# A change to a kernel

A Trainium2 kernel in raw Bass. Each change is traced through the code before it is run; then its result is given, and at the end why.

## The inputs

From the reference program:

~~~python
D_MODEL = 1024
BATCH = 1
SEQ = 1024
DEPTH = 1
MIX_WIDTH = D_MODEL // 2
HG_KEY_DIM = 128
HG_HEADS = MIX_WIDTH // HG_KEY_DIM
HG_VAL_DIM = MIX_WIDTH // HG_HEADS
HG_KEY_WIDTH = HG_HEADS * HG_KEY_DIM
HG_WIDTH = HG_HEADS * HG_VAL_DIM
HG_CHUNK = 64
DIFF_HEAD_DIM = 64
DIFF_HEADS = MIX_WIDTH // (2 * DIFF_HEAD_DIM)
DIFF_QK_WIDTH = DIFF_HEADS * 2 * DIFF_HEAD_DIM
DIFF_V_WIDTH = DIFF_HEADS * 2 * DIFF_HEAD_DIM
Q_BLOCK = 128
IN_WIDTH = 2 * HG_KEY_WIDTH + 2 * HG_WIDTH + 2 * DIFF_QK_WIDTH + 2 * DIFF_V_WIDTH + 2 * D_MODEL
RMS_EPS = 1e-6
kernel_name = "hybrid_hgrn2_diffattn_gated_block"
_drawn_inputs = setup_inputs
def setup_inputs(seed: int = 0) -> dict:
    key = jax.random.key(seed)
    ks = jax.random.split(key, 20)
    f32 = jnp.float32
    n = lambda k, shape, s: jax.random.normal(k, shape, f32) * s
    return {
        "x": n(ks[0], (BATCH, SEQ, D_MODEL), 1.0),
        "c": n(ks[1], (BATCH, D_MODEL), 1.0),
        "w_ada": n(ks[2], (DEPTH, D_MODEL, 3 * D_MODEL), D_MODEL ** -0.5),
        "b_ada": n(ks[3], (DEPTH, 3 * D_MODEL), 0.01),
        "g_pre": 1.0 + n(ks[4], (DEPTH, D_MODEL), 0.02),
        "g_post": 1.0 + n(ks[5], (DEPTH, D_MODEL), 0.02),
        "w_in": n(ks[6], (DEPTH, D_MODEL, IN_WIDTH), D_MODEL ** -0.5),
        "lb_logits": n(ks[7], (DEPTH + 1, HG_KEY_WIDTH), 0.5),
        "hg_norm_gain": 1.0 + n(ks[8], (DEPTH, HG_WIDTH), 0.02),
        "lambda_q1": n(ks[9], (DEPTH, DIFF_HEAD_DIM), 0.1),
        "lambda_k1": n(ks[10], (DEPTH, DIFF_HEAD_DIM), 0.1),
        "lambda_q2": n(ks[11], (DEPTH, DIFF_HEAD_DIM), 0.1),
        "lambda_k2": n(ks[12], (DEPTH, DIFF_HEAD_DIM), 0.1),
        "diff_norm_gain": 1.0 + n(ks[13], (DEPTH, DIFF_V_WIDTH), 0.02),
        "w_branch_a": n(ks[14], (DEPTH, HG_WIDTH, D_MODEL), HG_WIDTH ** -0.5),
        "w_branch_b": n(ks[15], (DEPTH, DIFF_V_WIDTH, D_MODEL), DIFF_V_WIDTH ** -0.5),
        "w_out": n(ks[16], (DEPTH, D_MODEL, D_MODEL), D_MODEL ** -0.5),
    }
def setup_inputs(seed=0):
    import zlib
    import numpy as np
    out = dict(_drawn_inputs(seed))
    spreads = {}
    factors = {'b_ada': 3.826,
     'g_pre': 3.243,
     'g_post': 13.595,
     'hg_norm_gain': 31.342,
     'lambda_q1': 27.691,
     'lambda_k1': 41.558,
     'lambda_k2': 37.352,
     'diff_norm_gain': 38.007,
     'lambda_q2': 8.0}
    for name, (base, spread) in spreads.items():
        noise = np.random.default_rng([zlib.crc32(name.encode()), seed]).standard_normal(out[name].shape)
        drawn = base * np.exp(spread * noise) if base else spread * noise
        out[name] = __import__('jax').numpy.asarray(drawn.astype(out[name].dtype))
    for name, factor in factors.items():
        out[name] = (out[name] * factor).astype(out[name].dtype)
    return out
~~~

## The kernel

This version passes the check below. Parts that the changes do not touch are left out, as marked.

~~~python
from contextlib import ExitStack
import numpy as np
import concourse.bass as bass
from concourse import mybir
ALU = mybir.AluOpType
ACT = mybir.ActivationFunctionType
AX_X = mybir.AxisListType.X
F32 = mybir.dt.float32
F32R = mybir.dt.float32r
I32 = mybir.dt.int32
P = 128
D = 1024
S = 1024
KT = D // P
NT = S // P
HALF = 512
HEADS = 4
# ... lines 18 to 32 left out
GROUPS = 4 * (HEADS + 2)
PROD = 7
STEPS = GROUPS * PROD
ROUND = 4 * PROD
PAIRS_OUT = NT // 2
END = STEPS + PAIRS_OUT * PROD
M1, M2, M6, M5, M7, M3, M4 = range(PROD)
# ... lines 40 to 48 left out
def use(n):
    return n - 6
def slot(v):
    return v % 4 if v < 8 else (v - 8) % 3
def ring_at(v):
    return v - 3 if v < 11 else v - 2
def high_on_act(g):
    return g >= 2
def act_highs(v):
    return v - use(2 * PROD)
def pool_highs(v):
    return v
def act_reads(n):
# ... lines 62 to 68 stand in the diff
QK_AT = [2, 7, 12, 17, 22, 27, 32, 36]
EXP_AT = [4, 9, 14, 19, 24, 29, 34, 37]
COMB_AT = [6, 11, 16, 21, 26, 31, 35, 39]
# ... lines 72 to 77 left out
F_AT = (10, 13)
LEV_AT = [18, 23, 28, 32, 37, 41, 45, 48]
VT_AT, KT_AT, ST_AT, O_AT, SSA_AT = (21, 26), (50, 51), (53, 54), (56, 57), (61, 63)
# ... lines 81 to 88 stand in the diff
    out = []
    for h in range(HEADS):
        s = m - ROUND_SLOTS * (h + 1)
# ... lines 92 to 99 left out
    for h in range(HEADS):
        s = m - ROUND_SLOTS * h
        if s in LEV_AT:
            out.append(("lev", h, LEV_AT.index(s)))
# ... lines 104 to 120 left out
    return before(u, [k for k, e in BANK_Y.items() if e == "act"])
def y_dve(u):
    return before(u, [k for k, e in BANK_Y.items() if e == "dve"])
# ... lines 124 to 131 left out
def build(nc, x, c, w_ada, b_ada, g_pre, g_post, w_in, lb_logits, hg_norm_gain, lambda_q1, lambda_k1,
          lambda_q2, lambda_k2, diff_norm_gain, w_branch_a, w_branch_b, w_out, out):
    ctx = ExitStack()
    with ctx:
        BLOCK = 4096
        START = SCRATCH + 128
        def block_at(name, at, n=1, dt=F32, shape=None):
            return nc.alloc_sbuf_tensor_at(name, shape or [P, int(n * 1024)], dt, offset=START + int(at * BLOCK))
        b_hi = [block_at(f"b_hi{m}", 4 * m, 2, F32R) for m in range(PROD)]
        b_lo = [block_at(f"b_lo{m}", 4 * m + 2, 2, F32R) for m in range(PROD)]
        b_raw = [block_at(f"b_raw{m}", 4 * m + 2, 2) for m in range(PROD)]
# ... lines 143 to 149 left out
        xq = [[block_at(f"xq{kh}{th}", 44 + 4 * kh + 2 * th, 2) for th in range(2)] for kh in range(2)]
# ... lines 151 to 188 left out
        wb_raw = [block_at(f"wb_raw{z}", 28 + z / 2, 0.5) for z in range(2)]
        wb_hi = [block_at(f"wb_hi{z}", 29 + z / 2, 0.5, F32R) for z in range(2)]
# ... lines 191 to 197 stand in the diff
        rows_o = [[block_at(f"rows_o{z}{j}", 36 + 2 * z + j) for j in range(2)] for z in range(2)]
        res = [block_at(f"res{n}", 40 + n) for n in range(4)]
# ... lines 200 to 219 left out
        mod_b, mod_1, mod_s = col(KT), col(KT), col(KT)
# ... lines 221 to 223 left out
        ss_x, r_x = col(NT), col(NT)
# ... lines 225 to 234 left out
        def sem(name):
            return ctx.enter_context(nc.semaphore(name))
# ... lines 237 to 248 left out
        s_rsq = sem("s_rsq")
        s_xna, s_xnb = sem("s_xna"), sem("s_xnb")
        s_xtr = sem("s_xtr")
        s_xt = sem("s_xt")
        s_acc = sem("s_acc")
        s_modp = sem("s_modp")
        s_mod = sem("s_mod")
        s_lb = sem("s_lb")
# ... lines 257 to 262 stand in the diff
        s_wq = [[sem(f"s_wq{z}_{m}") for m in range(4)] for z in range(2)]
        s_whi = sem("s_whi")
        s_whj = sem("s_whj")
        s_wsum = sem("s_wsum")
        s_wlo = sem("s_wlo")
        s_first = sem("s_first")
        s_proj = sem("s_proj")
# ... lines 270 to 276 left out
        s_unit = {n: sem("s_u_" + n) for n in ("ssa", "pv", "tr", "ssb", "vt", "lev", "kt", "dvt", "st", "o", "br", "qk")}
# ... lines 278 to 300 left out
        s_ysum = sem("s_ysum")
# ... lines 302 to 314 left out
        s_dsum = sem("s_dsum")
# ... lines 316 to 328 left out
        def part(t, n):
            return t[:, n * HALF:(n + 1) * HALF]
# ... lines 331 to 335 left out
        def y_tile(j, kh, t):
            v = y_all[:, :].rearrange("p (k n) -> p k n", k=KT)
            return v[:, 4 * kh:4 * kh + 4, (t + 4 * j) * P:(t + 4 * j + 1) * P]
        def in_four(t):
            return t.rearrange("p (k n) -> p k n", k=4)
# ... lines 341 to 349 left out
        def _(sp_):
            def load_w(g):
                for m in range(4):
                    j, kh = divmod(m, 2)
                    name, n = tile_of(g, j)
                    base = BASE[name] + P * n
                    sp_.dma_start(w_raw[g % 2][m][:, :].rearrange("p (k n) -> p k n", k=4),
                                  w_in_v[:, 4 * kh:4 * kh + 4, base:base + P]).then_inc(s_wq[g % 2][m], 16)
# ... lines 358 to 364 left out
            def load_half(g, kh):
                for j in range(2):
                    name, n = tile_of(g, j)
                    base = BASE[name] + P * n
                    sp_.dma_start(w_raw[g][2 * j + kh][:, :].rearrange("p (k n) -> p k n", k=4),
                                  w_in_v[:, 4 * kh:4 * kh + 4, base:base + P]).then_inc(s_wq[g][2 * j + kh], 16)
            w_mod = w_ada[0, :, 0:2 * D].rearrange("k (z f) -> k z f", z=2)
            def load_x(t):
                sp_.dma_start(x_in[:, t * D:(t + 1) * D], x_v[t * P:(t + 1) * P, :]).then_inc(s_xl[t], 16)
            def load_ada(p, kk):
# ... lines 375 to 389 stand in the diff
            sp_.wait_ge(s_acc, KT)
            for kk in range(KT):
                load_ada(2, kk)
            for half in range(2):
                load_half(half, 1)
            for n, t in enumerate((lambda_q1, lambda_k1, lambda_q2, lambda_k2)):
                sp_.dma_start(lam_in[:, n, :], t.to_broadcast([P, 64])).then_inc(s_lam, 16)
            for g in range(2, GROUPS):
                sp_.wait_ge(s_wlo, 6 if g == 2 else use(PROD * (g - 1)))
# ... lines 399 to 464 left out
        def _(pool):
# ... lines 466 to 482 left out
            def combine(dst, a, b, op):
                if sums[0]:
                    pool.wait_ge(s_wsum, sums[0])
                pool.tensor_tensor(dst[:, :], a[:, :], b[:, :], op).then_inc(s_wsum, 1)
# ... lines 487 to 494 stand in the diff
                if high_on_act(g):
                    pool.wait_ge(s_whj, act_highs(v) + 1)
                else:
                    pool.wait_ge(s_whi, pool_highs(v) + 1)
                pool.tensor_tensor(w_lo[slot(v)][:, :], raw[:, :], w_hi[slot(v)][:, :].bitcast(F32),
                                   ALU.subtract).then_inc(s_wlo, 1)
            def split(v, g, raw):
                if not high_on_act(g):
                    high(v, raw)
                low(v, g, raw)
            def first_sum(g):
                for e in (0, 2):
                    pool.wait_ge(s_wq[g % 2][e], 16 * (g // 2 + 1))
                combine(w_raw[g % 2][2], w_raw[g % 2][0], w_raw[g % 2][2], ALU.subtract)
            def weights(g, m):
                a11, a12, a21, a22 = w_raw[g % 2]
# ... lines 511 to 519 left out
                elif m == M6:
                    s2 = w_sum[slot(v)]
# ... lines 522 to 535 left out
            for v in range(8):
                kh, j = divmod(v, 4)
                ring_free(v)
                pool.wait_ge(s_wq[j // 2][2 * (j % 2) + kh], 16)
# ... lines 540 to 546 left out
            def wb_low(m):
# ... lines 548 to 551 left out
                pool.tensor_tensor(wb_lo[z][:, :], wb_raw[z][:, :], wb_hi[z][:, :].bitcast(F32),
                                   ALU.subtract).then_inc(s_wblo, 1)
            for m in range(2 * KT):
                wb_low(m)
            def combine_y(dst, a, b, op):
                pool.wait_ge(s_wsum, sums[0])
                pool.tensor_tensor(dst, a, b, op).then_inc(s_wsum, 1)
                sums[0] += 1
                pool.wait_ge(s_wsum, sums[0])
            def low_y(v, raw):
                ring_free(v)
# ... lines 563 to 590 stand in the diff
                low_y(v + M3, a12)
                low_y(v + M4, a22)
        @block.tensor
        def _(pe):
            def unit(u):
# ... lines 596 to 604 left out
                if name == "qk":
                    i = n
                    pe.wait_ge(s_pja, act_reads(at_product(h, 2, M4)))
                    pe.wait_ge(s_pjd, dve_reads(at_product(h, 3, M3)))
# ... lines 609 to 701 left out
            def mod_columns(p):
                a, b = PIECES[p]
                pe.wait_ge(s_acc, KT * (p + 1))
                if p:
                    pe.wait_ge(s_mod, p)
                for z in range(2):
                    for e in range(a, b):
                        c0 = 2 * P * a + z * P * (b - a) + P * (e - a)
                        last = pe.matmul(mod_bank[:, KT * z + e:KT * z + e + 1], acc[:, c0:c0 + P], ones[:, 0:1],
                                         start=True, stop=True)
                last.then_inc(s_modp, 1)
# ... lines 713 to 729 left out
            for kk in range(4):
                pe.wait_ge(s_bl, kk + 1)
                for j in range(4):
                    if kk == 0:
                        pe.wait_ge(s_wlo, j + 1)
# ... lines 735 to 737 left out
                        if j == 3:
                            pe.wait_ge(s_xt, 4)
                    first_product(j, 0, 0, kk)
                if kk == 0:
                    mod_columns(1)
# ... lines 743 to 747 left out
            for kk in range(4):
                pe.wait_ge(s_bl, 4 + kk + 1)
                for j in range(2):
                    if kk == 0:
                        pe.wait_ge(s_xt, KT + j + 1)
                    last = first_product(j, 0, 1, kk)
# ... lines 754 to 767 stand in the diff
                pe.wait_ge(s_wlo, 5 + j)
                for kk in range(4):
# ... lines 770 to 772 left out
                last.then_inc(s_proj if th else s_first, 1)
            for n in range(16):
# ... lines 775 to 778 left out
                if n % 8 == 0:
                    pe.wait_ge(s_wlo, 5 + j)
                last = first_product(j, 1, th, kk)
                if kk == 3:
                    last.then_inc(s_proj if th else s_first, 1)
            def product(n, half):
                g, m = divmod(n, PROD)
                v = use(n)
                if half == 0:
# ... lines 788 to 793 left out
                    pe.wait_ge(s_wlo, v + 1)
# ... lines 795 to 842 left out
            for n in range(4 * KT):
                branch(n)
                if n == 16:
                    pe.wait_ge(s_pja, act_reads(STEPS - 1))
                    pe.wait_ge(s_pjd, dve_reads(STEPS - 1))
# ... lines 848 to 855 left out
        def _(act):
# ... lines 857 to 861 left out
            def square(t):
                act.wait_ge(s_xl[t], 16)
                if t:
                    act.wait_ge(s_ssx, t)
                act.activation(sq_x[:, :], x_in[:, t * D:(t + 1) * D], ACT.Square,
                               accum_out=ss_x[:, t:t + 1]).then_inc(s_ssx, 1)
            def root(half):
                act.wait_ge(s_rx, half + 1)
                r = r_x[:, 4 * half:4 * half + 4]
# ... lines 871 to 877 stand in the diff
                act.activation(part(xq[kk // 4][half], kk % 4), xt_bank[n], ACT.Copy).then_inc(s_xt, 1)
            HI_OF = ((M1, M7), (M2, M3))
            def x_out_affine(e):
                th, kk = divmod(e, 4)
                n = KT * th + kk
                act.wait_ge(s_xtr, n + 1)
# ... lines 884 to 893 stand in the diff
            square(0)
            square(1)
# ... lines 896 to 899 left out
            act.activation(one_less_lb, lb_diff, ACT.Sigmoid, scale=-1.0).then_inc(s_sigc, 1)
            square(2)
            square(3)
            root(0)
            act.wait_ge(s_rsq, 1)
            for t in range(4):
                scale_x(t)
# ... lines 907 to 921 stand in the diff
                x_out_affine(e)
# ... lines 923 to 929 stand in the diff
                    act.wait_ge(s_proj, 5 + j)
                else:
                    act.wait_ge(s_first, j + 1)
                act.activation(part((f, q, stage, gate_a)[j], th), first_banks[j][th], ACT.Copy).then_inc(s_pja, 1)
            def sum_high(m, raw):
                act.activation(b_hi[m][:, :], raw[:, :], ACT.Copy).then_inc(s_bhi[m], 1)
            def event(n):
# ... lines 937 to 940 left out
                act.wait_ge(s_proj, use(n) + 1)
                bank = pj[n % 2]
                if m == M1:
                    if g > 2:
                        act.wait_ge(s_pjd, dve_reads(n - PROD + M7 - M1))
                    act.activation(snap_a[:, :], bank[:, :], ACT.Copy).then_inc(s_pja, 1)
                elif m == M6:
                    if g > 2:
                        act.wait_ge(s_pjd, dve_reads(n - PROD + M3 - M6))
                    act.activation(snap_b[:, :], bank[:, :], ACT.Copy).then_inc(s_pja, 1)
                elif m == M5:
                    act.wait_ge(s_pjd, dve_reads(n + M2 - M5))
                    act.activation(snap_a[:, :], bank[:, :], ACT.Copy).then_inc(s_pja, 1)
                elif g >= GROUPS:
                    t = g - GROUPS
                    act.wait_ge(s_ysum, 2 * KT)
# ... lines 957 to 985 left out
            def forget(r, half):
# ... lines 987 to 1003 left out
                act.activation(part(f, half), part(f, half), ACT.Identity, scale=one_less_lb[:, r:r + 1],
                               bias=lb[:, r:r + 1]).then_inc(s_f, 1)
# ... lines 1006 to 1011 left out
            def weight_high(n):
                g, m = divmod(n, PROD)
                a11, a12, a21, a22 = w_raw[g % 2]
# ... lines 1015 to 1025 left out
                raw = {M1: a11, M2: a12, M6: w_sum[slot(v)], M5: a11, M7: a21, M3: a12, M4: a22}[m]
                act.activation(w_hi[slot(v)][:, :], raw[:, :], ACT.Copy).then_inc(s_whj, 1)
            def exps(h, i):
# ... lines 1029 to 1033 left out
                for m in range(2):
# ... lines 1035 to 1039 left out
                    act.activation(dst[:, 0:w], sp[:, m, 0:w], ACT.Exp, bias=nm[:, 2 * (i % 2) + m:2 * (i % 2) + m + 1],
                                   scale=0.125, accum_out=den[:, 2 * (i % 2) + m:2 * (i % 2) + m + 1]).then_inc(s_exp, 1)
            def unit(u):
# ... lines 1043 to 1063 left out
                elif name == "kt":
                    act.wait_ge(s_unit["kt"], 2 * h + n + 1)
                    act.activation(part(kt, n), by[:, :], ACT.Copy).then_inc(s_ya, 1)
                elif name == "o":
                    act.wait_ge(s_unit["o"], 2 * h + n + 1)
                    if n == 0 and h:
                        act.wait_ge(s_kept[0], 16 * h)
                    act.activation(part(oa, n), by[:, :], ACT.Copy).then_inc(s_ya, 1)
                elif name == "ssa":
                    act.wait_ge(s_unit["ssa"], 2 * h + n + 1)
                    act.activation(part(rms, n), by[:, :], ACT.Copy, scale=UP * RS / P, bias=EPS * RS).then_inc(s_ya, 1)
                elif name == "ssb":
                    act.wait_ge(s_unit["ssb"], 2 * h + n + 1)
                    if n:
                        act.wait_ge(s_obh, 2 * h + 1)
                    act.activation(sig[:, :], bx[:, :], ACT.Copy, scale=UP * RS / P, bias=EPS * RS).then_inc(s_xa, 1)
            def o_high(b):
                act.wait_ge(s_or[b], 16 * HEADS)
                act.wait_ge(s_proj, use(STEPS - PROD + (M2 if b == 0 else M7)) + 1)
                for h in range(HEADS):
                    act.activation(o_hi[b][:, h * S:(h + 1) * S], o_raw[b][h][:, :], ACT.Copy).then_inc(s_ohi[b], 1)
            def wb_high(m):
                z = m % 2
                act.wait_ge(s_wb[z], 16 * (m // 2 + 1))
                if m >= 2:
                    act.wait_ge(s_unit["br"], 2 * (m - 1))
# ... lines 1090 to 1095 stand in the diff
                n, z = divmod(m, 2)
                for h, e in attention(m, ROOTB_AT):
# ... lines 1098 to 1103 left out
                if z == 0 and 2 * PROD <= n + 2 < STEPS and high_on_act((n + 2) // PROD):
# ... lines 1105 to 1108 left out
                for h, e in recurrence(m, GATEA_AT, GATEA_0):
# ... lines 1110 to 1112 left out
                    elif e == 0:
                        act.wait_ge(s_pjd, dve_reads(at_product(h, 1, M7)))
                        gate_sig(gate_a, 1)
                    else:
                        act.wait_ge(s_pja, act_reads(at_product(h, 1, M4)))
                        gate_sig(gate_a, 0)
                for h, e in attention(m, GATEB_AT):
                    if h and e == 0:
                        act.wait_ge(s_obh, 2 * h)
                    if e == 0:
                        act.wait_ge(s_pjd, dve_reads(at_product(h, 3, M7)))
                        gate_sig(gate_b, 1)
                    else:
                        act.wait_ge(s_pja, act_reads(at_product(h, 3, M4)))
# ... lines 1127 to 1130 left out
                if z == 1 and x == 0 and g > 4 * (HEADS + 1):
                    for p, j, half in ((M2, 0, 0), (M7, 1, 1), (M3, 0, 1)):
                        merge_gate(g - 1, p, j, half)
                if z == 1 and x in (1, 2, 3, 4) and 4 * (HEADS + 1) <= g < GROUPS:
                    merge_gate(g - 4, *((M2, 0, 0), (M4, 1, 0), (M7, 1, 1), (M3, 0, 1))[x - 1])
                for h, p in attention(m, EXP_AT):
                    exps(h, ROWS[p])
                for h, e in recurrence(m, SQA_AT):
                    act.wait_ge(s_clipa, 2 * h + e + 1)
                    act.activation(part(k, e), part(k, e), ACT.Square, scale=DOWN).then_inc(s_sqa, 1)
# ... lines 1141 to 1143 left out
                for h, e in attention(m, SQB_AT):
                    act.wait_ge(s_clipb, 2 * h + e + 1)
                    t = (sig, p1)[e][:, 0:HALF]
# ... lines 1147 to 1157 stand in the diff
                    sum_high(e, b_raw[e])
                if m == 59:
                    act.wait_ge(s_lamd, 1)
                    act.activation(lam_exp, lam_sum, ACT.Exp).then_inc(s_lame, 1)
                if m == 2 * (STEPS - PROD + M2 + 3):
                    o_high(0)
                if m == 2 * (STEPS - PROD + M7 + 2):
# ... lines 1165 to 1167 left out
            def y_high(n):
                g, m = divmod(n, PROD)
                t = g - GROUPS
                v = use(n)
                a11, a12, a21, a22 = [y_tile(j, kh, t) for j in range(2) for kh in range(2)]
# ... lines 1173 to 1184 stand in the diff
                if n % 2 == 0 and 2 <= n < 4 * KT - 2:
                    wb_high(n // 2 + 1)
                if n == 6:
                    act.wait_ge(s_olo[0], HEADS)
                    act.wait_ge(s_wo[0], 16)
                    sum_high(M1, b_raw[M1])
                if n == 10:
                    act.wait_ge(s_olo[1], HEADS)
                    act.wait_ge(s_t1, 5)
                    sum_high(M5, b_raw[M5])
                if n == 18:
                    act.wait_ge(s_t2, 5)
                    act.wait_ge(s_unit["br"], 16)
                    sum_high(M6, b_raw[M4])
                    act.wait_ge(s_gb, 1)
                    act.activation(gp_row[:, 0:HALF], pj[0][:, :], ACT.Copy)
                    act.activation(gp_row[:, HALF:D], pj[1][:, :], ACT.Copy).then_inc(s_gpr, 1)
                if n == 20:
                    act.wait_ge(s_wo[3], 16)
                    sum_high(M2, b_raw[M2])
                if n == 24:
                    act.activation(t_o, ones[:, 0:1], ACT.Sqrt)
                if n == 28:
                    y_high(STEPS + M1)
# ... lines 1209 to 1212 left out
            def root_o(i):
                act.wait_ge(s_ro, i + 1)
                act.activation(r_o[:, i:i + 1], r_o[:, i:i + 1], ACT.Sqrt, scale=RS_HALF * RS_HALF).then_inc(s_rsqo, 1)
# ... lines 1216 to 1226 stand in the diff
                    sum_high(M7, b_raw[M7])
                if t == 0 and x == 2:
                    sum_high(M4, b_raw[M4])
# ... lines 1230 to 1243 left out
            act.wait_ge(s_proj, use(END - 1) + 1)
# ... lines 1245 to 1247 left out
        def _(dve):
# ... lines 1249 to 1259 left out
            def norm(half):
                dve.wait_ge(s_ssx, 4 * half + 4)
                ts = slice(4 * half, 4 * half + 4)
                then(dve.tensor_scalar(ss_x[:, ts], ss_x[:, ts], RS / D, EPS * RS, ALU.mult, ALU.add))
                dve.reciprocal(r_x[:, ts], ss_x[:, ts]).then_inc(s_rx, 1)
            def scale_x(t):
                x_t = x_in[:, t * D:(t + 1) * D]
                dve.tensor_scalar(x_t, x_t, r_x[:, t:t + 1], None, ALU.mult).then_inc(s_xnb, 1)
            def add_ada(p, kk):
# ... lines 1269 to 1274 left out
                else:
                    dve.wait_ge(s_acc, KT * p + kk)
                    dve.scalar_tensor_tensor(out=part_acc, in0=ada[p][kk][:, :], scalar=c_silu[:, kk:kk + 1], in1=part_acc,
                                             op0=ALU.mult, op1=ALU.add).then_inc(s_acc, 1)
            def mod_piece(p):
# ... lines 1280 to 1282 left out
                then(dve.tensor_tensor(mod_both[:, :, a:b], psum[:, :, a:b], b_both[:, :, a:b], ALU.add))
                dve.scalar_tensor_tensor(out=mod_s[:, a:b], in0=mod_1[:, a:b], scalar=1.0, in1=pre_col[:, a:b], op0=ALU.add,
                                         op1=ALU.mult).then_inc(s_mod, 1)
            LO_OF = ((M1, M7), (M2, M3))
            def block_low(e):
                kh, th, kk = e // 8, e // 4 % 2, e % 4
                m = LO_OF[kh][th]
# ... lines 1290 to 1295 stand in the diff
                dve.wait_ge(s_xt, KT * th + 4 * kh + kk + 1)
                dve.wait_ge(s_mod, 2 if kh == 0 else 3)
                dve.tensor_scalar(t, t, mod_s[:, 4 * kh + kk:4 * kh + kk + 1], mod_b[:, 4 * kh + kk:4 * kh + kk + 1],
                                  ALU.mult, ALU.add).then_inc(s_b, 1)
            def sum_5(kk):
# ... lines 1301 to 1307 stand in the diff
            norm(0)
            for kk in range(3, KT):
# ... lines 1310 to 1321 left out
            mod_piece(1)
            affine(2)
# ... lines 1324 to 1333 stand in the diff
            for e in range(4, 8):
# ... lines 1335 to 1348 stand in the diff
            dve.wait_ge(s_t2, 4)
# ... lines 1350 to 1358 stand in the diff
            def event(n):
                g, m = divmod(n, PROD)
# ... lines 1361 to 1363 left out
                j, half = {M2: (0, 0), M7: (1, 1), M3: (0, 1)}[m]
                snap = snap_b if m == M3 else snap_a
                if g >= GROUPS:
                    t = g - GROUPS
                    dve.wait_ge(s_ysum, 2 * KT)
                    if t >= 2:
                        dve.wait_ge(s_out[t % 2], 32 * (t // 2))
                    dve.wait_ge(s_proj, use(n) + 1)
                    dve.wait_ge(s_pja, act_reads({M2: n - 1, M7: n - 1, M3: n - 3}[m]))
                    dve.tensor_tensor(part(rows_o[t % 2][j], half), pj[n % 2][:, :], snap[:, :], ALU.add).then_inc(s_pjd, 1)
                    return
                name, e = tile_of(g, j)
                if name == "f":
                    dve.wait_ge(s_unit["st"], 2 * r)
                elif name == "q":
                    dve.wait_ge(s_unit["o"], 2 * r)
                elif name == "i" and r:
                    dve.wait_ge(s_unit["dvt"], 2 * r)
                elif name == "i":
                    dve.wait_ge(s_blo[M6], 1)
# ... lines 1384 to 1509 left out
            for m in range(2 * PROD, SLOTS + 2):
# ... lines 1511 to 1539 left out
                if m in range(30, 54, 3):
# ... lines 1541 to 1544 left out
                    else:
                        dve.wait_ge(s_agd, kk)
                        dve.scalar_tensor_tensor(out=acc_g[:, :], in0=ada_g[kk % 4][:, :], scalar=c_silu[:, kk:kk + 1],
                                                 in1=acc_g[:, :], op0=ALU.mult, op1=ALU.add).then_inc(s_agd, 1)
# ... lines 1549 to 1556 left out
                if m == 61:
                    dve.wait_ge(s_lame, 1)
                    then(dve.tensor_tensor(neg_lam, lam_exp[:, 1:2], lam_exp[:, 0:1], ALU.subtract))
                    then(dve.tensor_scalar(neg_lam, neg_lam, -LAM_INIT, None, ALU.add))
                if m == 54:
                    dve.wait_ge(s_gps, 1)
                    then(dve.tensor_tensor(gate_col, bx[:, 0:KT], b_gate, ALU.add))
                    dve.tensor_tensor(gate_col, gate_col, post_col, ALU.mult).then_inc(s_gp, 1)
                if m == 2 * (STEPS - PROD + M6 + 3):
                    o_low(0)
            o_low(1)
            def combine_w(m, a, b, done):
                dve.tensor_tensor(b_raw[m][:, :], a[:, :], b[:, :], ALU.subtract).then_inc(done, 1)
# ... lines 1570 to 1575 stand in the diff
                if n == 0:
                    dve.wait_ge(s_ms, 25)
                elif n == 2 * KT:
                    dve.wait_ge(s_ms, 28)
                    dve.wait_ge(s_pja, act_reads(STEPS - 1))
                dve.wait_ge(s_unit["br"], n + 1)
# ... lines 1582 to 1584 left out
                else:
                    dve.tensor_tensor(part(sb[m], half), bank[:, :], part(sb[m], half), ALU.mult).then_inc(s_bro, 1)
                    dve.wait_ge(s_bro, n + 1)
                    dve.tensor_tensor(part(sb[m], half), part(y[m], half), part(sb[m], half), ALU.add).then_inc(s_ysum, 1)
# ... lines 1589 to 1593 left out
                if n == 8:
                    dve.wait_ge(s_t1, 5)
                    dve.wait_ge(s_wo[2], 16)
                    dve.wait_ge(s_proj, use(STEPS - 1) + 1)
                    combine_w(M4, wo_22, b_raw[M5], s_t2)
                if n == 10:
                    dve.wait_ge(s_t2, 5)
                    low_w(M1, b_raw[M1], 1)
                if n == 12:
                    low_w(M5, b_raw[M5], 2)
                if n == 18:
                    low_w(M6, b_raw[M4], 2)
                if n == 20:
                    dve.wait_ge(s_wo[3], 16)
                    dve.wait_ge(s_blo[M6], 2)
                    combine_w(M4, b_raw[M2], b_raw[M4], s_t4)
# ... lines 1610 to 1615 stand in the diff
                dve.reciprocal(r_o[:, i:i + 1], ss_o[:, i:i + 1]).then_inc(s_ro, 1)
            def scale_o(i):
# ... lines 1618 to 1621 left out
            def finish_o(i):
# ... lines 1623 to 1626 left out
                dve.scalar_tensor_tensor(out=rows_o[t % 2][j][:, :], in0=scaled[j][:, :], scalar=r_o[:, i:i + 1],
                                         in1=res[i % 4][:, :], op0=ALU.mult, op1=ALU.add).then_inc(s_fin, 1)
# ... lines 1629 to 1640 stand in the diff
                event(n - 1)
# ... lines 1642 to 1647 stand in the diff
                    scale_o(2 * t - 1)
                if t and x == 2:
# ... lines 1650 to 1656 left out
                if x == PROD - 1:
                    dve.wait_ge(s_pjd, dve_reads(n - 1))
                    scale_o(2 * t)
                    if t == PAIRS_OUT - 1:
                        dve.wait_ge(s_y2s, NT - 1)
                        then(dve.tensor_scalar(part_o, ss_o[:, NT - 1:NT], RS / D, EPS * RS, ALU.mult, ALU.add))
# ... lines 1663 to 1669 left out
            dve.tensor_tensor(part(scaled[1], 0), pj[(END - 1) % 2][:, :], part(gp_row, 0), ALU.mult).then_inc(s_gps_o, 1)
# ... lines 1671 to 1691 left out
~~~

## The check

Each version is built for the chip and then run in the instruction-level simulator with its race detector on. The run must end, and the outputs must be finite and agree with the reference within bounds. A version can fail by a data race, a semaphore race, a deadlock, NaN or inf, wrong values, a read of memory that it has not written, or a refusal by the build. The simulator fills memory that was never written with NaN and refuses most reads of bytes that still belong to an earlier tile.

## Change 1, to the kernel above

~~~diff
--- before.py
+++ after.py
@@ -62,7 +62,7 @@
     return sum((m % PROD) in COPIED for m in range(n + 1))
 def dve_reads(n):
     return sum((m % PROD) in ADDED for m in range(2 * PROD, n + 1))
-DVE_AFFINE = [2, 3] + list(range(8, 16))
+DVE_AFFINE = [2, 3] + list(range(8, 12))
 SLOTS = 2 * STEPS
 ROUND_SLOTS = 2 * ROUND
 ROWS = [7, 6, 5, 4, 3, 2, 1, 0]
@@ -81,8 +81,8 @@
 CLIPA_AT, SQA_AT, OVERA_AT, ROOTA_AT, FINA_AT = (58, 59), (59, 60), (63, 70), (73, 73), (75, 76)
 GATEA_AT, MULA_AT = (25, 28), (26, 29)
 GATEA_0, MULA_0 = (30, 33), (31, 34)
-SUM_HIGH_AT = {16: M6, 20: M5, 24: M7, 28: M4}
-SUM_LOW_AT = {17: M6, 21: M5, 26: M7, 30: M4}
+SUM_HIGH_AT = {20: M7, 24: M4}
+SUM_LOW_AT = {17: M6, 22: M7, 27: M4}
 EVICT_AT = {19: (2, 0), 23: (2, 1), 27: (3, 0), 29: (3, 1)}
 PIECES = [(0, 2), (2, 4), (4, 8)]
 def units(m):
@@ -191,7 +191,7 @@
         wb_lo = [block_at(f"wb_lo{z}", 52 + z / 2, 0.5, F32R) for z in range(2)]
         wo_12 = block_at("wo_12", 24, 2)
         wo_22 = block_at("wo_22", 30, 2)
-        y_sum = block_at("y_sum", 29, 0.5)
+        y_sum = block_at("y_sum", 54, 0.5)
         gp_row = block_at("gp_row", 53)
         sq_o = block_at("sq_o", 28)
         scaled = [block_at(f"scaled{j}", (52, 30)[j]) for j in range(2)]
@@ -257,6 +257,7 @@
         s_gain = sem("s_gain")
         s_dv = sem("s_dv")
         s_b, s_bh, s_bl = sem("s_b"), sem("s_bh"), sem("s_bl")
+        s_ba = sem("s_ba")
         s_t1, s_t2, s_t3, s_t4 = sem("s_t1"), sem("s_t2"), sem("s_t3"), sem("s_t4")
         s_bhi = [sem(f"s_bhi{m}") for m in range(PROD)]
         s_blo = [sem(f"s_blo{m}") for m in range(PROD)]
@@ -375,15 +376,13 @@
                 a, b = PIECES[p]
                 sp_.dma_start(ada[p][kk][:, :].rearrange("p (z f) -> p z f", z=2),
                               w_mod[kk * P:(kk + 1) * P, :, a * P:b * P]).then_inc(s_ada[p % 2][kk // 2], 16)
+            load_half(0, 0)
             for t in range(4):
                 load_x(t)
             for kk in range(KT):
                 load_ada(0, kk)
-            load_half(0, 0)
-            load_ada(1, 0)
-            load_ada(1, 1)
             load_half(1, 0)
-            for kk in range(2, KT):
+            for kk in range(KT):
                 load_ada(1, kk)
             for t in range(4, NT):
                 load_x(t)
@@ -487,8 +486,10 @@
                 sums[0] += 1
                 pool.wait_ge(s_wsum, sums[0])
             def ring_free(v):
-                if v >= 4:
+                if v == use(2 * PROD):
                     pool.wait_ge(s_proj, ring_at(v))
+                elif v >= 4:
+                    pool.wait_ge(s_proj, max(ring_at(v), 4 if v == 6 else 0))
             def high(v, raw):
                 pool.tensor_copy(w_hi[slot(v)][:, :], raw[:, :]).then_inc(s_whi, 1)
             def low(v, g, raw):
@@ -563,28 +564,22 @@
                 pool.wait_ge(s_whj, act_highs(v) + 1)
                 pool.tensor_tensor(in_four(w_lo[slot(v)][:, :]), raw, in_four(w_hi[slot(v)][:, :].bitcast(F32)),
                                    ALU.subtract).then_inc(s_wlo, 1)
-            def first_sum_y(t):
-                pool.wait_ge(s_ysum, KT)
-                combine_y(y_tile(1, 0, t), y_tile(0, 0, t), y_tile(1, 0, t), ALU.subtract)
             s2 = in_four(y_sum[:, :])
-            def second_sum_y(t):
-                pool.wait_ge(s_ysum, 2 * KT)
-                pool.wait_ge(s_unit["br"], 4 * KT)
-                combine_y(s2, y_tile(1, 1, t), y_tile(1, 0, t), ALU.subtract)
-            first_sum_y(0)
             for t in range(PAIRS_OUT):
                 a11, a12, a21, a22 = [y_tile(j, kh, t) for j in range(2) for kh in range(2)]
                 v = use(STEPS + PROD * t)
                 low_y(v + M1, a11)
                 low_y(v + M2, a12)
+                pool.wait_ge(s_wlo, v + M6)
                 if t == 0:
-                    second_sum_y(0)
+                    pool.wait_ge(s_ysum, 2 * KT)
+                    combine_y(a12, a12, a22, ALU.subtract)
+                    low_y(v + M6, s2)
                 else:
-                    pool.wait_ge(s_dsum, 2 * t)
-                pool.wait_ge(s_wlo, v + M6)
-                combine_y(a11, s2, a11, ALU.add)
-                low_y(v + M6, s2)
-                combine_y(a12, a12, a22, ALU.subtract)
+                    pool.wait_ge(s_dsum, 2 * t + 4)
+                    combine_y(a11, s2, a11, ALU.add)
+                    low_y(v + M6, s2)
+                    combine_y(a12, a12, a22, ALU.subtract)
                 low_y(v + M5, a11)
                 low_y(v + M7, a21)
                 combine_y(a12, a12, a21, ALU.add)
@@ -754,14 +749,14 @@
                     if kk == 3:
                         last.then_inc(s_proj, 1)
                 x_block(KT + 3 + kk)
+            mod_columns(2)
             x_block(2 * KT - 1)
-            pe.wait_ge(s_xt, 2 * KT)
-            for j in (2, 3):
+            for j in (3, 2):
                 if j == 3:
                     pe.wait_ge(s_mod, len(PIECES))
+                else:
+                    pe.wait_ge(s_xt, 2 * KT)
                 for kk in range(4):
-                    if j == 2 and kk == 2:
-                        mod_columns(2)
                     last = first_product(j, 0, 1, kk)
                 last.then_inc(s_proj, 1)
             for j, th in ((0, 0), (1, 0), (0, 1), (1, 1)):
@@ -871,7 +866,7 @@
                 act.activation(r, r, ACT.Sqrt, scale=RS_HALF * RS_HALF).then_inc(s_rsq, 1)
             def scale_x(t):
                 x_t = x_in[:, t * D:(t + 1) * D]
-                act.activation(x_t, x_t, ACT.Copy, scale=r_x[:, t:t + 1]).then_inc(s_xna, 1)
+                act.activation(x_t, x_t, ACT.Copy, scale=r_x[:, t:t + 1]).then_inc(s_xna if t < 4 else s_xnb, 1)
             def x_out(n):
                 half, kk = divmod(n, KT)
                 act.wait_ge(s_xtr, n + 1)
@@ -884,10 +879,18 @@
                 act.wait_ge(s_mod, kk // 2 + 1)
                 act.activation(part(xq[0][th], kk), xt_bank[n], ACT.Identity, scale=mod_s[:, kk:kk + 1],
                                bias=mod_b[:, kk:kk + 1]).then_inc(s_xt, 1)
+            def affine(e):
+                kk = e % 4
+                t = part(xq[1][1], kk)
+                act.wait_ge(s_xt, e + 1)
+                act.wait_ge(s_mod, 3)
+                act.activation(t, t, ACT.Identity, scale=mod_s[:, 4 + kk:5 + kk], bias=mod_b[:, 4 + kk:5 + kk]).then_inc(s_ba, 1)
             def block_high(e):
                 kh, th, kk = e // 8, e // 4 % 2, e % 4
                 if e in DVE_AFFINE:
                     act.wait_ge(s_b, DVE_AFFINE.index(e) + 1)
+                elif e >= 12:
+                    act.wait_ge(s_ba, e - 11)
                 else:
                     act.wait_ge(s_xt, KT * th + kk + 1)
                 act.activation(part(b_hi[HI_OF[kh][th]], kk), part(xq[kh][th], kk), ACT.Copy).then_inc(s_bh, 1)
@@ -907,15 +910,19 @@
             for e in range(2):
                 x_out_affine(e)
                 block_high(e)
-            for n in range(2, 6):
-                x_out(n)
+            x_out(2)
+            x_out(3)
             square(4)
             square(5)
+            x_out(4)
+            x_out(5)
+            square(6)
+            square(7)
             block_high(2)
             block_high(3)
-            square(6)
-            square(7)
             root(1)
+            act.wait_ge(s_rsq, 2)
+            scale_x(7)
             x_out(6)
             x_out(7)
             for e in range(4, 8):
@@ -923,7 +930,12 @@
                 block_high(e)
             for n in range(KT + 4, 2 * KT):
                 x_out(n)
-            for e in range(8, 16):
+            for kk in range(4):
+                block_high(8 + kk)
+                affine(12 + kk)
+            act.wait_ge(s_t1, 4)
+            act.activation(b_hi[M5][:, :], b_raw[M5][:, :], ACT.Copy).then_inc(s_bhi[M5], 1)
+            for e in range(12, 16):
                 block_high(e)
             def first_out(j, th):
                 if th:
@@ -1090,6 +1102,8 @@
                 act.activation(wb_hi[z][:, :], wb_raw[z][:, :], ACT.Copy).then_inc(s_wbhi, 1)
             forget(0, 0)
             first_out(1, 0)
+            act.wait_ge(s_t2, 4)
+            sum_high(M6, b_raw[M6])
             forget(0, 1)
             first_out(1, 1)
             for m in range(2 * PROD, SLOTS + 2):
@@ -1147,11 +1161,7 @@
                     act.activation(t, t, ACT.Square, scale=DOWN).then_inc(s_sqb, 1)
                 if m in SUM_HIGH_AT:
                     e = SUM_HIGH_AT[m]
-                    if e == M6:
-                        act.wait_ge(s_t2, 4)
-                    elif e == M5:
-                        act.wait_ge(s_t1, 4)
-                    elif e == M7:
+                    if e == M7:
                         act.wait_ge(s_t3, 1)
                     else:
                         act.wait_ge(s_t4, 1)
@@ -1173,12 +1183,12 @@
                 act.wait_ge(s_proj, ring_at(v))
                 if m in (M1, M2, M4):
                     act.wait_ge(s_ysum, {M1: KT - 1, M2: 2 * KT - 1, M4: 2 * KT}[m])
-                elif t == 0:
-                    act.wait_ge(s_wsum, 5 * (GROUPS - 2) + {M6: 2, M5: 3, M7: 1, M3: 5}[m])
                 elif m in (M6, M7):
-                    act.wait_ge(s_dsum, 2 * t if m == M6 else 2 * t - 1)
+                    act.wait_ge(s_dsum, (2 * t + 4 if m == M6 else 2 * t + 3) if t else (3 if m == M6 else 1))
+                elif m == M5 and t == 0:
+                    act.wait_ge(s_dsum, 4)
                 else:
-                    act.wait_ge(s_wsum, 5 * (GROUPS - 1) + 3 * (t - 1) + (1 if m == M5 else 3))
+                    act.wait_ge(s_wsum, 5 * (GROUPS - 2) + 2 + 3 * t - (2 if m == M5 else 0))
                 raw = {M1: a11, M2: a12, M6: in_four(y_sum[:, :]), M5: a11, M7: a21, M3: a12, M4: a22}[m]
                 act.activation(in_four(w_hi[slot(v)][:, :]), raw, ACT.Copy).then_inc(s_whj, 1)
             for n in range(4 * KT):
@@ -1216,11 +1226,12 @@
             y_high(STEPS + M2)
             act.wait_ge(s_unit["br"], 4 * KT)
             sum_high(M3, wo_22)
+            y_high(STEPS + M6)
             for n in range(STEPS, END):
                 t, x = divmod(n - STEPS, PROD)
                 if n > STEPS:
                     event(n - 1)
-                if n + 2 < END:
+                if STEPS < n < END - 2:
                     y_high(n + 2)
                 if t == 0 and x == 1:
                     act.wait_ge(s_t3, 2)
@@ -1290,6 +1301,9 @@
                 dve.wait_ge(s_bh, e + 1)
                 dve.tensor_tensor(part(b_lo[m], kk), part(xq[kh][th], kk), part(b_hi[m], kk).bitcast(F32),
                                   ALU.subtract).then_inc(s_bl, 1)
+            def sum_low(m, raw):
+                dve.wait_ge(s_bhi[m], 1)
+                dve.tensor_tensor(b_lo[m][:, :], raw[:, :], b_hi[m][:, :].bitcast(F32), ALU.subtract).then_inc(s_blo[m], 1)
             def affine(e):
                 kh, th, kk = e // 8, e // 4 % 2, e % 4
                 t = part(xq[kh][th], kk)
@@ -1301,7 +1315,7 @@
                 dve.tensor_tensor(part(b_raw[M5], kk), part(xq[0][1], kk), part(xq[0][0], kk), ALU.subtract).then_inc(s_t1, 1)
             def sum_6(kk):
                 dve.wait_ge(s_t1, kk + 1)
-                dve.wait_ge(s_b, DVE_AFFINE.index(12 + kk) + 1)
+                dve.wait_ge(s_ba, kk + 1)
                 dve.tensor_tensor(part(b_raw[M6], kk), part(xq[1][1], kk), part(b_raw[M5], kk), ALU.subtract).then_inc(s_t2, 1)
             for kk in range(3):
                 add_ada(0, kk)
@@ -1324,10 +1338,10 @@
             affine(3)
             block_low(2)
             block_low(3)
+            norm(1)
             add_ada(2, 0)
-            norm(1)
             dve.wait_ge(s_rsq, 2)
-            for t in range(4, NT):
+            for t in range(4, NT - 1):
                 scale_x(t)
             add_ada(2, 1)
             add_ada(2, 2)
@@ -1335,14 +1349,16 @@
                 block_low(e)
                 add_ada(2, e - 1)
             add_ada(2, 7)
-            for kk in range(4):
-                sum_5(kk)
+            sum_5(0)
+            sum_5(1)
             mod_piece(2)
             for e in range(8, 12):
                 affine(e)
+            sum_5(2)
             for kk in range(4):
                 block_low(8 + kk)
-                affine(12 + kk)
+                if kk == 0:
+                    sum_5(3)
             for kk in range(4):
                 block_low(12 + kk)
                 sum_6(kk)
@@ -1350,9 +1366,7 @@
             dve.tensor_tensor(b_raw[M4][:, :], xq[1][0][:, :], b_raw[M6][:, :], ALU.subtract).then_inc(s_t4, 1)
             dve.wait_ge(s_proj, 4)
             dve.tensor_tensor(b_raw[M7][:, :], xq[1][1][:, :], xq[0][1][:, :], ALU.subtract).then_inc(s_t3, 1)
-            def sum_low(m, raw):
-                dve.wait_ge(s_bhi[m], 1)
-                dve.tensor_tensor(b_lo[m][:, :], raw[:, :], b_hi[m][:, :].bitcast(F32), ALU.subtract).then_inc(s_blo[m], 1)
+            sum_low(M5, b_raw[M5])
             dve.wait_ge(s_gain, 1)
             dve.wait_ge(s_sigc, 3)
             dve.wait_ge(s_const, N_CONST)
@@ -1570,6 +1584,8 @@
             def low_w(m, raw, done):
                 dve.wait_ge(s_bhi[m], done)
                 dve.tensor_tensor(b_lo[m][:, :], raw[:, :], b_hi[m][:, :].bitcast(F32), ALU.subtract).then_inc(s_blo[m], 1)
+            b11, b12, b21, b22 = [y_tile(j, kh, 0) for j in range(2) for kh in range(2)]
+            s2 = in_four(y_sum[:, :])
             for n in range(4 * KT):
                 b, mh = divmod(n, 2 * KT)
                 m, half = divmod(mh, 2)
@@ -1610,6 +1626,18 @@
                 if n == 22:
                     dve.wait_ge(s_t4, 2)
                     low_w(M2, b_raw[M2], 1)
+                if n == 26:
+                    dve.wait_ge(s_ysum, KT)
+                    dve.tensor_tensor(b21, b11, b21, ALU.subtract).then_inc(s_dsum, 1)
+                if n == 30:
+                    dve.wait_ge(s_dsum, 1)
+                    dve.wait_ge(s_ysum, 2 * KT - 2)
+                    dve.tensor_tensor(s2[:, 0:3, :], b22[:, 0:3, :], b21[:, 0:3, :], ALU.subtract).then_inc(s_dsum, 1)
+            dve.wait_ge(s_ysum, 2 * KT)
+            dve.tensor_tensor(s2[:, 3:4, :], b22[:, 3:4, :], b21[:, 3:4, :], ALU.subtract).then_inc(s_dsum, 1)
+            dve.wait_ge(s_dsum, 3)
+            dve.wait_ge(s_wlo, use(STEPS + M1) + 1)
+            dve.tensor_tensor(b11, s2, b11, ALU.add).then_inc(s_dsum, 1)
             def norm_o(i):
                 dve.wait_ge(s_y2s, i + 1 if i < NT - 2 else NT)
                 then(dve.tensor_scalar(ss_o[:, i:i + 1], ss_o[:, i:i + 1], RS / D, EPS * RS, ALU.mult, ALU.add))
@@ -1629,12 +1657,11 @@
             def sums_y(t):
                 a11, a12, a21, a22 = [y_tile(j, kh, t) for j in range(2) for kh in range(2)]
                 dve.tensor_tensor(a21, a11, a21, ALU.subtract).then_inc(s_dsum, 1)
-                dve.wait_ge(s_dsum, 2 * t - 1)
+                dve.wait_ge(s_dsum, 2 * t + 3)
                 dve.wait_ge(s_wlo, use(STEPS + PROD * (t - 1) + M6) + 1)
-                dve.tensor_tensor(in_four(y_sum[:, :]), a22, a21, ALU.subtract).then_inc(s_dsum, 1)
+                dve.tensor_tensor(s2, a22, a21, ALU.subtract).then_inc(s_dsum, 1)
             dve.wait_ge(s_unit["br"], 4 * KT)
             combine_w(M7, wo_22, wo_12, s_t3)
-            low_w(M3, wo_22, 1)
             last = rows_o[1][1]
             for n in range(STEPS + 1, END):
                 t, x = divmod(n - STEPS, PROD)
@@ -1642,6 +1669,7 @@
                 if t == 0 and x == 2:
                     dve.wait_ge(s_t3, 2)
                     low_w(M7, b_raw[M7], 2)
+                    low_w(M3, wo_22, 1)
                     low_w(M4, b_raw[M4], 2)
                 if t and x == 1:
                     dve.wait_ge(s_pja, act_reads(STEPS + PROD * (t - 1) + M4))
~~~

### Trace

1. Hunks in order.
- DVE_AFFINE loses 12..15. SUM_HIGH_AT becomes M7 at 20 and M4 at 24; SUM_LOW_AT becomes 17, 22, 27.
- y_sum moves from block 29 to block 54. Semaphore s_ba is new.
- SP loads are reordered. Pool's ring_free asks s_proj 4 for v=6.
- Pool's y section drops first_sum_y and second_sum_y; those sums move to DVE under s_dsum.
- PE runs mod_columns(2) before x_block(15), then j=3 before j=2.
- ACT takes scale_x(7) on s_xnb, affine 12..15 on s_ba, early b_hi[M5] and M6 highs, new y_high waits, and M6's y_high ahead of the final loop.
- DVE gets sum_low earlier, sum_6 on s_ba, norm(1) earlier, tiles 4..6 only, split sum_5, early sum_low(M5), four y sums for t=0, and M3's low at x==2.

2. Ring. Does swapping j=3 and j=2 break the slot counts? s_proj 1 and 2 are j=0 and j=1; 3 is now j=3 and 4 is j=2. v=6 uses slot 2, held by v=2; ring_at(6)=3 would be met by j=3, but `max(ring_at(v), 4 if v == 6 else 0)` gives 4. v=7 (slot 3) asks 4, which covers j=3. v=4 and v=5 ask 1 and 2. v=8 = use(14) still asks ring_at(8)=5, the same number as before. DVE's `dve.wait_ge(s_proj, 4)` before overwriting b_lo[M7] still means all four products, whatever their order.

3. PE banks. j=3 drops the wait on s_xt 16 and keeps `pe.wait_ge(s_mod, len(PIECES))`; j=2 waits s_xt 16. mod_piece(2) reads the mod bank before s_mod 3, so j=3 may overwrite that bank. Whether any x-transpose bank equals mod_bank or j=3's bank is in left-out lines. mod_columns(2) waits s_acc 24 and s_mod 2.

4. x_block(11) is issued at kk=0 of the preceding PE loop, whose kk=3 pass needs s_bl 8. DVE's sum_5(0) and sum_5(1) then wait on nothing, and mod_piece(2) follows mod_columns(2). ACT's x_out(15) waits for x_block(15), which is behind no ACT work later than x_out(14). No cycle.

5. Early ACT and DVE order. ACT does x_out(2..5), squares 4..7, block_high(2), block_high(3), root(1). block_high(2) needs affine(2), which needs mod_piece(1) and hence mod_columns(1); PE needs s_xt 4 there, given by x_out(3). norm(1) waits s_ssx 8, and square(7) precedes block_high(2). SP's moved loads come before its wait on s_acc, and load_ada has no wait in its body.

6. scale_x(7). ACT waits `s_rsq, 2`, and root(1) already needed s_ssx 8, so square(7) has read the tile. s_xnb is now raised by two engines, three times by DVE and once by ACT. A wait for 4 is satisfied only by all; a wait for 1, 2 or 3 would be ambiguous. x_block's wait is left out. This is an open risk.

7. s_ba chain. ACT affine(12+kk) waits s_xt 13+kk, which is x_out(12+kk), and s_mod 3. block_high(12..15) waits s_ba 1..4 and block_low waits s_bh 13..16. sum_6(kk) waits s_t1 kk+1 and s_ba kk+1. DVE_AFFINE.index of 8..11 gives 2..5, so s_b 3..6 matches affine(8..11).

8. sum_5 split and b_hi[M5]. sum_5(2) and sum_5(3) stand after affine(11) and block_low(8). block_low(8) needs block_high(8), which needs s_b 3. ACT's M5 high waits s_t1 4 after block_high(11) and affine(15); neither needs DVE beyond s_b 6. Then bh 13 follows, which block_low(12) awaits: no cycle. sum_5's inputs xq[0][*] were settled through s_bh 8.

9. sum_low(M5) overwrites b_raw[M5] (blocks 14 to 16) in place. Its other readers are sum_6 and ACT's M5 high; `dve.wait_ge(s_t2, 4)` and sum_low's own `dve.wait_ge(s_bhi[m], 1)` precede the overwrite, so they have completed. M6's high waits s_t2 4; M7's high waits s_t3 1, itself behind s_proj 4. Low at 22 and 27 follows ACT's 20 and 24.

10. DVE y sums, t=0. b21 = b11 - b21 at n=26 needs k 0..3, both halves: s_ysum 8. At n=30, s2[0:3] needs b22 rows k=4..6; m=6, half 1 is mh=13, count 14 = 2*KT-2. The last row waits 16. s_dsum reaches 1, 2, 3. `dve.wait_ge(s_dsum, 3)` orders the read of s2, and `s_wlo, use(STEPS + M1) + 1` orders the overwrite of b11 after Pool's low, itself after ACT's high. The fourth increment follows.

11. Consumers. ACT M7 waits 1, M6 waits 3, M5 waits 4. For t=1, sums_y gives 5 and 6; M7 waits 2t+3=5, M6 and Pool 2t+4=6. At t=3 the counts are 9 and 10, matching. s_wsum: t=0 now adds 2 and later trips 3. M3 waits base+2+3t, giving 2, 5, 8, 11. M5 at t=1 waits base+3, exactly the a11 sum.

12. Pool's a12 subtraction at t=0 waits s_wlo v+M6 = v+2, so low M2, and hence high M2, have read a12; s_ysum 16 covers a22. Its later a12 + a21 follows low M7, which reaches s_dsum 1 through s_whj. DVE's overwrite of y_sum at t=1 waits M6's low of t=0; its own earlier read has completed by s_dsum 5.

13. Progress. ACT's M1 high is at n=28, before the wait for br, so s_wlo for M1 arrives and DVE reaches combine_w(M7). y_high(STEPS+M6) stands before the loop, and the guard `STEPS < n < END - 2` keeps every other trip once. low_w(M3) at STEPS+2 precedes product STEPS+5; scaled[1] over wo_22's first block is written later on DVE.

14. y_sum at block 54 occupies 54 to 54.5, above gp_row (53) and clear of wb_hi (29), which justifies the lost br wait. Other owners of block 54, and the end of the column area, are left out.

15. Weighing. No printed line yields a fault. The riskiest new access is DVE's in-place b11, closed by `dve.wait_ge(s_wlo, use(STEPS + M1) + 1)`. The remaining doubts are s_xnb's hidden wait, the mod bank, and the hidden owners of blocks 12 to 14 and 54. The forecast is a pass.

Verdict before the run: it passes the check (chance of passing: 75 in 100).

### Result

The version passed the check. It also gave the right result on a Trainium2 chip.

## Why change 1 passed

A near version deadlocked:

~~~text
DeadlockException: Deadlock detected!
simulate(): machine quiescent with 44 timeline(s) still parked — deadlock:
  core 0 I-1851: parked on SemWait { wait: SyncWait { sync_type: semaphore, id: 139, ant_name: Some("s_bl"), wait_mode: sem_ge_imm, wait_value: Some(10), wait_reg: None }, receive_overhead_ns: 29 }
  core 0 I-1871: parked on DeviceAcqu
~~~

From that version to this one:

~~~diff
--- before.py
+++ after.py
@@ -883,5 +883,5 @@
                 kk = e % 4
                 t = part(xq[1][1], kk)
-                act.wait_ge(s_xt, KT + e - 3)
+                act.wait_ge(s_xt, e + 1)
                 act.wait_ge(s_mod, 3)
                 act.activation(t, t, ACT.Identity, scale=mod_s[:, 4 + kk:5 + kk], bias=mod_b[:, 4 + kk:5 + kk]).then_inc(s_ba, 1)
~~~

The most fragile spot is the new ACT `affine`. It rescales `part(xq[1][1], kk)` in place and must follow the copies into it, which ACT itself issues in `for n in range(KT + 4, 2 * KT)`.

`act.wait_ge(s_xt, e + 1)` asks 13, 14, 15, 16 for e = 12..15. `x_out(n)` brings `s_xt` to n + 1, so these are exactly the copies n = 12..15, all already queued on ACT.

The near version asked `KT + e - 3`, that is 17, 18, 19, 20. The printed increments, one per copy n = 0..15, stop at 16, and ACT issues them, so ACT parks at its first `affine(12)`.

By then `block_high(8)` has been issued, since it precedes `affine(12)`. DVE's `block_low(8)` therefore completes and `s_bl` is 9. `block_high(9)` is never issued, so `block_low(9)` stays on `dve.wait_ge(s_bh, e + 1)`, which is 10.

The message's wait on `s_bl` for 10 is that missing increment; the waiter is likely PE.

Deciding rule, from the code: a wait can ask no more than the increments issued before it on its own queue, when that queue is the only producer.

The trace in hindsight. The forecast was right. Step 7 decided it: it matched `s_xt` 13+kk to `x_out(12+kk)`, the count the near version missed. Steps 4 and 8 rightly found no cycle around the same ACT and DVE sequence.

Recounted: `s_b` 3..6 for e = 8..11, `s_ba` 1..4, `s_dsum` 4 then 5 and 6 at t=1 and 9 and 10 at t=3, `s_wsum` offsets 2, 5, 8, 11, and `y_sum` at 54 to 54.5.

Steps 3, 6, 14 and 15 left doubts on unprinted lines: the mod bank, the wait on `s_xnb`, and owners of blocks 12 to 14 and 54. The simulator pass shows no fault the checker detects there; the correct chip run shows no harm in that run.

To carry over. When work moves to the engine that produces the semaphore it waits on, count that semaphore's increments already issued on that queue and compare the first and last wait values with them.
